# A change to a kernel

A Trainium2 kernel in Tile for eight cores. Each change is traced through the code before it is run; then its result is given, and at the end why.

## The inputs

From the reference program:

~~~python
D_MODEL = 1024
BATCH = 1
SEQ = 512
DEPTH = 2
N_MEM = 256
GROUP_WIDTH = 512
D_MIX = 4 * GROUP_WIDTH
NORM_EPS = 1e-6
RET_HEADS = 4
RET_HEAD_DIM = 128
RET_CHUNK = 128
ROPE_BASE = 10000.0
SSD_HEADS = 8
SSD_HEAD_DIM = 64
SSD_GROUPS = 2
SSD_STATE = 128
SSD_CONV = 4
SSD_CHUNK = 128
SSD_BC = SSD_GROUPS * SSD_STATE
SSD_CONV_DIM = GROUP_WIDTH + 2 * SSD_BC
SSD_NORM_GROUP = GROUP_WIDTH // SSD_GROUPS
DT_MIN = 1e-3
DT_MAX = 1e-1
A_INIT_MIN = 1.0
A_INIT_MAX = 16.0
SB_HEADS = 4
SB_HEAD_DIM = 128
SB_BLOCK = 128
MEM_HEADS = 4
MEM_HEAD_DIM = 128
IN_SIZES = (GROUP_WIDTH, GROUP_WIDTH, GROUP_WIDTH, GROUP_WIDTH,
            SSD_CONV_DIM, GROUP_WIDTH, SSD_HEADS,
            GROUP_WIDTH, GROUP_WIDTH, GROUP_WIDTH, GROUP_WIDTH,
            GROUP_WIDTH, GROUP_WIDTH)
D_IN = sum(IN_SIZES)
kernel_name = 'hymba_style_ret_ssd_stickbreak_mem'
_drawn_inputs = setup_float32
def setup_float32(seed: int = 0) -> dict:
    key = jax.random.key(0)
    ks = jax.random.split(key, 14)
    f32 = jnp.float32
    def gain(k, shape):
        return 1.0 + 0.02 * jax.random.normal(k, shape, f32)
    dt0 = jnp.exp(jax.random.uniform(ks[7], (DEPTH, SSD_HEADS), f32, math.log(DT_MIN), math.log(DT_MAX)))
    return {
        'x': jax.random.normal(ks[0], (BATCH, SEQ, D_MODEL), f32),
        'mem': jax.random.normal(ks[1], (BATCH, N_MEM, D_MODEL), f32),
        'pre_norm_g': gain(ks[2], (DEPTH, D_MODEL)),
        'post_norm_g': gain(ks[3], (DEPTH, D_MODEL)),
        'w_in': jax.random.normal(ks[4], (DEPTH, D_MODEL, D_IN), f32) * D_MODEL ** -0.5,
        'conv_w': jax.random.normal(ks[5], (DEPTH, SSD_CONV, SSD_CONV_DIM), f32) * SSD_CONV ** -0.5,
        'conv_b': 0.02 * jax.random.normal(ks[6], (DEPTH, SSD_CONV_DIM), f32),
        'dt_bias': dt0 + jnp.log(-jnp.expm1(-dt0)),
        'a_log': jnp.log(jax.random.uniform(ks[8], (DEPTH, SSD_HEADS), f32, A_INIT_MIN, A_INIT_MAX)),
        'd_skip': gain(ks[9], (DEPTH, SSD_HEADS)),
        'ssd_norm_g': gain(ks[10], (DEPTH, GROUP_WIDTH)),
        'mem_norm_g': gain(ks[11], (DEPTH, D_MODEL)),
        'w_mem_kv': jax.random.normal(ks[12], (DEPTH, D_MODEL, 2 * GROUP_WIDTH), f32) * D_MODEL ** -0.5,
        'w_out': jax.random.normal(ks[13], (DEPTH, D_MIX, D_MODEL), f32) * D_MIX ** -0.5,
    }
def setup_float32(seed=0):
    import zlib
    import numpy as np
    out = dict(_drawn_inputs(seed))
    spreads = {}
    factors = {'post_norm_g': 2.747, 'd_skip': 5.026, 'ssd_norm_g': 3.499, 'mem_norm_g': 8.0}
    for name, (base, spread) in spreads.items():
        noise = np.random.default_rng([zlib.crc32(name.encode()), seed]).standard_normal(out[name].shape)
        drawn = base * np.exp(spread * noise) if base else spread * noise
        out[name] = jnp.asarray(drawn.astype(out[name].dtype))
    for name, factor in factors.items():
        out[name] = (out[name] * factor).astype(out[name].dtype)
    return out
def setup_inputs():
    return {k: jnp.asarray(v).astype(jnp.bfloat16) for k, v in setup_float32(0).items()}
~~~

## The kernel

This version passes the check below.

~~~python
import math
import numpy as np
import ml_dtypes
import concourse.bass as bass
from concourse import mybir
from contextlib import ExitStack
F32 = mybir.dt.float32
BF = mybir.dt.bfloat16
ACT = mybir.ActivationFunctionType
ALU = mybir.AluOpType
AX = mybir.AxisListType
ENG = mybir.EngineType
GROUPS = [list(range(8))]
NEG = -1.0e30
EPS = 1e-6
SCALE = 128 ** -0.5
OFS = [0, 512, 896, 1152]
def input_shard_spec():
    return {"x": (None, ("core_a", "core_b"), None)}
def _tables():
    bf = ml_dtypes.bfloat16
    d = 128
    inv = 10000.0 ** (-np.arange(0, d, 2, dtype=np.float64) / d)
    t = np.arange(512, dtype=np.float64)
    ang = t[:, None] * inv[None, :]
    cos = np.concatenate([np.cos(ang), np.cos(ang)], 1).T
    sin = np.concatenate([np.sin(ang), np.sin(ang)], 1).T
    g = 1.0 - 2.0 ** (-5.0 - np.arange(4))
    tab = np.zeros((4, 128, 4, 512))
    for h in range(4):
        dk = g[h] ** (256 - t) * SCALE
        dq = g[h] ** (t - 256)
        tab[h, :, 0], tab[h, :, 1] = cos * dk, sin * dk
        tab[h, :, 2], tab[h, :, 3] = cos * dq, sin * dq
    p = np.arange(128)
    rot = np.zeros((128, 128))
    rot[p[64:], p[64:] - 64] = -1.0
    rot[p[:64], p[:64] + 64] = 1.0
    k_, m_ = p[:, None], p[None, :]
    consts = np.stack([
        np.eye(128),
        rot,
        np.where(k_ > m_, -1.0, 0.0),
        -np.ones((128, 128)),
        np.full((128, 128), 1.0 / 128),
        np.where(k_ <= m_, 0.0, NEG),
        np.ones((128, 128)),
        np.where(k_ < m_, 0.0, NEG),
        np.where(k_ <= m_, 1.0, 0.0),
    ], 1)
    cf = np.stack([np.eye(128), np.ones((128, 128))], 1)
    pc = np.zeros((8, 2))
    pc[:4] = (1.0, 1.0 / 128)
    pc[4:] = (SCALE, 0.0)
    return tab.astype(bf), consts.astype(bf), cf.astype(np.float32), pc.astype(np.float32)
def kernel(tc, ins, outs):
    nc = tc.nc
    V, S, G, PE = nc.vector, nc.scalar, nc.gpsimd, nc.tensor
    out = outs[0]
    pid = nc.partition_id()
    half = pid % 2
    pair = pid // 2
    grp = pid // 4
    hd = pid % 4
    tab_n, consts_n, cf_n, pc_n = _tables()
    tab_d = nc.inline_tensor(tab_n, "ropetab")
    consts_d = nc.inline_tensor(consts_n, "constsb")
    cf_d = nc.inline_tensor(cf_n, "constsf")
    pc_d = nc.inline_tensor(pc_n, "percore")
    es = ExitStack()
    cp = es.enter_context(tc.sbuf_pool(name="const", bufs=1))
    wp = es.enter_context(tc.sbuf_pool(name="wts", bufs=1))
    ap = es.enter_context(tc.sbuf_pool(name="act", bufs=1))
    pj = es.enter_context(tc.psum_pool(name="pj", bufs=3))
    ps = es.enter_context(tc.psum_pool(name="ps", bufs=5))
    def pjt(shape, dt=F32):
        return pj.tile(shape, dt, tag="pj", name="pj")
    def pst(shape, dt=F32):
        return ps.tile(shape, dt, tag="ps", name="ps")
    def st(shape, dt, tag, bufs=1):
        return ap.tile(shape, dt, tag=tag, name=tag, bufs=bufs)
    def mm(o, l, r, start=True, stop=True):
        PE.matmul(o, l, r, start=start, stop=stop, skip_group_check=True)
    def act(o, i, f, **kw):
        return S.activation(o, i, f, **kw)
    flight = []
    depth = 3
    def dma(o, i):
        d = nc.sync.dma_start(out=o, in_=i)
        if len(flight) >= depth:
            tc.add_manual_dep(d.ins, flight[-depth].ins.name,
                              mybir.DependencyInfo(mybir.DependencyClass.Sync, mybir.DependencyReason.DATA),
                              reason="bounded prefetch")
        flight.append(d)
        return d
    xf = cp.tile([128, 1024], BF, name="xf")
    nc.sync.dma_start(out=xf[:], in_=ins["x"][0])
    cb = cp.tile([128, 9, 128], BF, name="cb")
    ident, rot, ntri, nones, o128, cmask, ones, smask, kmask = (cb[:, i, :] for i in range(9))
    vec = cp.tile([64, 128], BF, name="vec")
    V.memset(vec[32:64, :], 0.0)
    nc.sync.dma_start(out=vec[0:16, :], in_=ins["pre_norm_g"].rearrange("l (k p) -> (l k) p", p=128))
    WID = dict(z=72, u=128, g=128, gm=128, k=128, q=128, qm=128, v=128, mkv=256)
    W = []
    for l in range(2):
        w = {nm: wp.tile([128, 8, wd], BF, name=f"w_{nm}{l}") for nm, wd in WID.items()}
        w["out"] = [wp.tile([128, 4, 512], BF, name=f"w_o{i}{l}") for i in range(4)]
        W.append(w)
    hcol = grp * 3592 + hd * 128
    def ld(dst, l, col, n):
        dma(dst, ins["w_in"][l][:, bass.ds(col, n)].rearrange("(k p) c -> p k c", p=128))
    def load_zu(l):
        w = W[l]
        ld(w["z"][:, :, 0:64], l, pid * 64 + 3072, 64)
        dma(w["z"][:, :, 64:72], ins["w_in"][l][:, 3584:3592].rearrange("(k p) c -> p k c", p=128))
        ld(w["u"][:, :, 0:64], l, pid * 64 + 2048, 64)
        ld(w["u"][:, :, 64:128], l, pid * 64 + 2560, 64)
    def load_in(l):
        w = W[l]
        ld(w["g"][:], l, hcol + 1536, 128)
        ld(w["gm"][:], l, pair * 128 + 6152, 128)
        if l == 0:
            load_mkv(0)
        ld(w["k"][:], l, hcol + 512, 128)
        if l == 0:
            dma(tab[:], tab_d[bass.ds(hd, 1), :, :, :].rearrange("a p c t -> (a p) c t"))
        ld(w["q"][:], l, hcol, 128)
        ld(w["qm"][:], l, pair * 128 + 5640, 128)
        ld(w["v"][:], l, hcol + 1024, 128)
    def load_mkv(l):
        for q in range(2):
            dma(W[l]["mkv"][:, :, q * 128:(q + 1) * 128],
                ins["w_mem_kv"][l][:, bass.ds(pair * 128 + q * 512, 128)].rearrange("(k p) c -> p k c", p=128))
    def load_out(l):
        for q in (1, 0, 2, 3):
            dma(W[l]["out"][q][:],
                ins["w_out"][l][q * 512:(q + 1) * 512, bass.ds(half * 512, 512)].rearrange("(t p) c -> p t c", p=128))
    memn = cp.tile([128, 2, 1024], BF, name="memn")
    cf = cp.tile([128, 2, 128], F32, name="cf")
    tab = cp.tile([128, 4, 512], BF, name="tab")
    pg = cp.tile([128, 2, 512], BF, name="pg")
    depth = 8
    dma(memn[:], ins["mem"][0].rearrange("(b p) d -> p b d", p=128))
    load_zu(0)
    nc.sync.dma_start(out=vec[32:40, :], in_=ins["ssd_norm_g"].rearrange("l (k p) -> (l k) p", p=128))
    sl = bass.ds(pid * 64, 64)
    nc.sync.dma_start(out=vec[40:48, :].rearrange("r (q c) -> r q c", q=2),
                      in_=ins["conv_w"].rearrange("l k (q c) -> (l k) q c", q=2)[:, :, sl])
    nc.sync.dma_start(out=vec[48:50, :].rearrange("r (q c) -> r q c", q=2),
                      in_=ins["conv_b"].rearrange("l (q c) -> l q c", q=2)[:, :, sl])
    dma(cf[:], cf_d[:, :, :])
    depth = 3
    load_in(0)
    dma(pg[:, 0, :], ins["post_norm_g"][0, bass.ds(half * 512, 512)].partition_broadcast(128))
    load_out(0)
    depth = 2
    load_mkv(1)
    load_zu(1)
    load_in(1)
    dma(pg[:, 1, :], ins["post_norm_g"][1, bass.ds(half * 512, 512)].partition_broadcast(128))
    load_out(1)
    identf, onesf = cf[:, 0, :], cf[:, 1, :]
    sse = cp.tile([128, 1], F32, name="sse")
    ln32 = cp.tile([128, 1], F32, name="ln32")
    epst = cp.tile([128, 1], F32, name="epst")
    ssx = cp.tile([128, 1], F32, name="ssx")
    xs = cp.tile([128, 512], F32, name="xs")
    vt = cp.tile([128, 50], F32, name="vt")
    pgk = cp.tile([128, 2, 4], F32, name="pgk")
    dconv = cp.tile([128, 2, 4, 128], BF, name="dconv")
    sc = cp.tile([128, 3, 2], F32, name="sc")
    nega = cp.tile([128, 2], F32, name="nega")
    dsk = cp.tile([64, 2, 64], BF, name="dsk")
    memT = cp.tile([128, 8, 256], BF, name="memT")
    rmem = cp.tile([128, 2], F32, name="rmem")
    rbc = cp.tile([128, 2, 128], F32, name="rbc")
    kmT = [cp.tile([128, 2, 256], BF, name=f"kmT{l}") for l in range(2)]
    vm = [cp.tile([128, 2, 128], BF, name=f"vm{l}") for l in range(2)]
    def rsqrt(o, i, scale, n=128):
        t = st([128] + list(o.shape[1:]), F32, "rst%d" % o.free_size(), 2)
        act(t[0:n], i, ACT.Ln, scale=scale, bias=epst[0:n, :])
        act(o, t[0:n], ACT.Exp, scale=-0.5)
    def exchange(dsts, srcs, **kw):
        with tc.collective(replica_groups=GROUPS, shared_outs=[d[:] for d in dsts], sems=len(dsts)) as cc:
            ns = [cc.remote_dma_broadcast_einops(d[:], s, remote_sem=rs, **kw) for d, s, rs in zip(dsts, srcs, cc.sems)]
            for d, n, rs in zip(dsts, ns, cc.sems):
                cc.wait_inc(rs, n, acquire=[d[:]])
        return dsts
    def gather(dst, src, pat):
        return exchange([dst], [src], repeat=pat)[0]
    def warm(n):
        p = pst([128, 512])
        for _ in range(n):
            mm(p[:], ident, cbf[:, 0:512])
    cbf = cb[:].rearrange("p a b -> p (a b)")
    def send_hidden(l, r1):
        hn = st([128, 512], BF, "hn", 2)
        V.tensor_scalar(hn[:], xs[:], r1[:], None, ALU.mult)
        tp = pst([128, 4, 128], BF)
        for j in range(4):
            PE.transpose(tp[:, j, :], hn[:, j * 128:(j + 1) * 128], ident)
        mine = [st([128, 2, 128], BF, "mine%d" % c, 2) for c in range(2)]
        for c in range(2):
            V.tensor_tensor(mine[c][:], tp[:, 2 * c:2 * c + 2, :],
                            pgk[:, l, 2 * c:2 * c + 2].unsqueeze(2).to_broadcast([128, 2, 128]), ALU.mult)
        return exchange([st([128, 8, 2, 128], BF, "hT%d" % c) for c in range(2)], [m[:] for m in mine],
                        repeat="R p j r -> S p R j r")
    scal = cp.tile([128, 3, 16], BF, name="scal")
    pc = cp.tile([128, 2], F32, name="pc")
    def setup():
        S.preload_act_table_set("natural_log_exp_and_others")
        S.dma_start(out=cb[:], in_=consts_d[:, :, :])
        S.dma_start(out=vec[16:32, :], in_=ins["mem_norm_g"].rearrange("l (k p) -> (l k) p", p=128))
        V.memset(epst[:], EPS)
        r1 = st([128, 1], F32, "r1", 2)
        act(st([128, 1024], BF, "mb", 1)[:], xf[:], ACT.Square, accum_out=ssx[:])
        rsqrt(r1[:], ssx[:], 1.0 / 1024)
        for i, nm in enumerate(("dt_bias", "a_log", "d_skip")):
            S.dma_start(out=scal[:, i, :], in_=ins[nm].rearrange("l h -> (l h)").partition_broadcast(128))
        V.tensor_scalar(sse[:], ssx[:], 1024 * EPS, None, ALU.add)
        V.memset(ln32[:], math.log(32.0))
        V.tensor_copy(xs[:], xf[:, bass.ds(half * 512, 512)])
        vps = pst([128, 32], BF)
        PE.transpose(vps[:], vec[0:32, :], ident[0:32, 0:32])
        V.tensor_copy(vt[:, 0:32], vps[:])
        warm(2)
        for l in range(2):
            V.tensor_copy(pgk[:, l, :], vt[:, bass.ds(half * 4 + l * 8, 4)])
        return r1
    def setup2(part):
        if part == 0:
            S.dma_start(out=pc[:], in_=pc_d[bass.ds(pid, 1), :].rearrange("a c -> (a c)").partition_broadcast(128))
            for l in range(2):
                V.tensor_copy(sc[:, :, l:l + 1], scal[:, :, bass.ds(pid + l * 8, 1)])
            act(nega[:], sc[:, 1, :], ACT.Exp)
            V.tensor_scalar(nega[:], nega[:], -1.0, None, ALU.mult)
            return
        vps = pst([128, 32], BF)
        PE.transpose(vps[:], vec[32:64, :], ident[32:64, 32:64])
        V.tensor_copy(vt[:, 32:50], vps[:, 0:18])
        conv_diag(0)
    def conv_diag(l):
        for k in range(4):
            V.tensor_scalar(dconv[:, l, k, :], ident, vt[:, 40 + l * 4 + k:41 + l * 4 + k], None, ALU.mult)
    def skip_diag():
        for l in range(2):
            V.tensor_scalar(dsk[:, l, :], ident[0:64, 0:64], sc[0:64, 2, l:l + 1], None, ALU.mult)
        conv_diag(1)
    mss = cp.tile([128, 2], F32, name="mss")
    def mem_prep():
        for b in range(2):
            act(st([128, 1024], BF, "mb", 1)[:], memn[:, b, :], ACT.Square, accum_out=mss[:, b:b + 1])
            for q in range(2):
                tp = pst([128, 4, 128], BF)
                for j in range(4):
                    PE.transpose(tp[:, j, :], memn[:, b, (q * 4 + j) * 128:(q * 4 + j + 1) * 128], ident)
                V.tensor_copy(memT[:, q * 4:(q + 1) * 4, b * 128:(b + 1) * 128], tp[:])
        rsqrt(rmem[:], mss[:], 1.0 / 1024)
    dr = cp.tile([128, 2, 128], F32, name="dr")
    def mem_norm(part):
        if part == 0:
            for b in range(2):
                V.tensor_scalar(dr[:, b, :], identf, rmem[:, b:b + 1], None, ALU.mult)
            return
        rp = pst([128, 2, 128])
        mm(rp[:], onesf, dr[:])
        V.tensor_copy(rbc[:], rp[:])
    mgt = cp.tile([128, 8, 256], BF, name="mg")
    def mem_scale_in(l):
        for k in range(8):
            V.tensor_scalar(mgt[:, k, :], memT[:, k, :], vt[:, 16 + l * 8 + k:17 + l * 8 + k], None, ALU.mult)
    def mem_kv(l):
        mg = mgt
        kp = pjt([128, 256])
        for k in range(8):
            mm(kp[:], W[l]["mkv"][:, k, 0:128], mg[:, k, :], k == 0, k == 7)
        vp = pjt([128, 2, 128])
        for b in range(2):
            for k in range(8):
                mm(vp[:, b, :], mg[:, k, b * 128:(b + 1) * 128], W[l]["mkv"][:, k, 128:256], k == 0, k == 7)
        return kp, vp
    def mem_kv_finish(l, kp, vp):
        kf = st([128, 256], F32, "kf")
        V.tensor_tensor(kf[:], kp[:], rbc[:].rearrange("p b m -> p (b m)"), ALU.mult)
        V.tensor_copy(kmT[l][:, 0, :], kf[:])
        V.tensor_tensor(kmT[l][:, 1, :], kf[:], kmT[l][:, 0, :], ALU.subtract)
        for b in range(2):
            V.tensor_scalar(vm[l][:, b, :], vp[:, b, :], rmem[:, b:b + 1], None, ALU.mult)
    def prep_weights(l):
        wv = W[l]["v"]
        s = st([128, 8], F32, "wvs")
        V.tensor_reduce(s[:], wv[:], AX.X, ALU.add)
        V.tensor_scalar(s[:], s[:], pc[:, 1:2], None, ALU.mult)
        G.tensor_tensor(wv[:], wv[:], s[:].unsqueeze(2).to_broadcast([128, 8, 128]), ALU.subtract)
    def scale_wout(l):
        for t in range(4):
            V.tensor_scalar(W[l]["out"][1][:, t, :], W[l]["out"][1][:, t, :],
                            vt[:, 32 + l * 4 + t:33 + l * 4 + t], None, ALU.mult)
    def layer(l, hT):
        w = W[l]
        kt = [(e * 4 + c * 2 + j, c, e, j) for c in range(2) for e in range(2) for j in range(2)]
        hq = [st([128, 8, 2, 64], BF, "hq%d" % c) for c in range(2)]
        def proj(nm, m, own=False, ks=range(8), p=None):
            n = 256 if own else 512
            p = p or pjt([128, n])
            src = hq if own else hT
            for i in ks:
                k, c, e, j = kt[i]
                mm(p[0:m, :], w[nm][:, k, 0:m], src[c][:, e::2, j, :], i == 0, i == 7)
            return p
        pz = proj("z", 72, ks=range(4), p=pst([128, 512]))
        pu = proj("u", 128, ks=range(4))
        if l:
            gp = proj("g", 128, ks=range(4))
        proj("z", 72, ks=range(4, 8), p=pz)
        if l == 0:
            setup2(0)
        dth = st([72, 2, 512], BF, "dth")
        V.tensor_copy(dth[64:72, 0, :], pz[64:72, :])
        V.tensor_tensor(dth[64:72, 1, :], pz[64:72, :], dth[64:72, 0, :], ALU.subtract)
        proj("u", 128, ks=range(4, 8), p=pu)
        if l == 0:
            gp = proj("g", 128)
        else:
            proj("g", 128, ks=range(4, 8), p=gp)
        dps = pst([128, 4, 8])
        for i in range(4):
            for q in range(2):
                mm(dps[:, i, :], dth[64:72, q, i * 128:(i + 1) * 128], ident[64:72, 64:72], q == 0, q == 1)
        xr = st([128, 515], BF, "xr")
        V.memset(xr[:, 0:3], 0.0)
        V.tensor_copy(xr[:, 3:515], pu[:])
        dtr = st([128, 4, 1], F32, "dtr")
        V.tensor_scalar(dtr[:], dps[:, :, bass.ds(pid, 1)], sc[:, 0, l:l + 1], None, ALU.add)
        dtr = dtr[:].rearrange("p a b -> p (a b)")
        dl = st([128, 4], F32, "dl")
        V.tensor_scalar(dl[:], dtr, 30.0, None, ALU.min)
        if l == 0:
            setup2(1)
        act(dl[:], dl[:], ACT.Exp)
        act(dl[:], dl[:], ACT.Ln, bias=1.0)
        S.preload_act_table_set("silu_and_others")
        def own_rows(c):
            V.tensor_copy(hq[c][:].rearrange("p r j f -> p (r j) f"),
                          hT[c][:, :, :, bass.ds(half * 64, 64)].rearrange("p r j f -> p (r j) f"))
        own_rows(0)
        V.tensor_tensor(dl[:], dl[:], dtr, ALU.max)
        da = st([128, 4], F32, "da")
        V.tensor_scalar(da[:], dl[:], nega[:, l:l + 1], None, ALU.mult)
        dd = st([128, 2, 4], BF, "dd")
        V.tensor_copy(dd[:, 0, :], da[:])
        V.tensor_tensor(dd[:, 1, :], da[:], dd[:, 0, :], ALU.subtract)
        own_rows(1)
        cps = pst([128, 512])
        for k in range(4):
            mm(cps[:], dconv[:, l, k, :], xr[:, k:k + 512], k == 0, k == 3)
        pm = proj("gm", 128, True)
        ac = pst([128, 4])
        for q in range(2):
            mm(ac[:], kmask, dd[:, q, :], q == 0, False)
            for i in range(3):
                mm(ac[:, i + 1:4], ones, dd[:, q, i:i + 1].to_broadcast([128, 3 - i]), False, q == 1 and i == 2)
        xc = st([128, 512], BF, "xc")
        act(xc[:], cps[:], ACT.Silu, bias=vt[:, 48 + l:49 + l])
        bcg = gather(st([64, 8, 512], BF, "bcg"), xc[64:128, :], "R p f -> S p R f")
        am = st([128, 2, 4], F32, "am")
        V.tensor_copy(am[:, 0, :], ac[:])
        V.tensor_scalar(am[:, 1, :], ac[:], -1.0, None, ALU.mult)
        dg = st([128, 4, 128], F32, "dg")
        for i in range(4):
            V.tensor_scalar(dg[:, i, :], identf, am[:, 0, i:i + 1], None, ALU.mult)
        zs = st([64, 512], BF, "zs")
        act(zs[:], pz[0:64, :], ACT.Silu)
        gate = st([128, 512], BF, "gate")
        act(gate[:], gp[:], ACT.Silu)
        kp = proj("k", 128, ks=range(4))
        xtp = pst([128, 4, 64], BF)
        for i in range(4):
            PE.transpose(xtp[:, i, :], xc[0:64, i * 128:(i + 1) * 128], ident[0:64, 0:64])
        xdt = st([128, 4, 64], BF, "xdt")
        V.tensor_tensor(xdt[:], xtp[:], dl[:].unsqueeze(2).to_broadcast([128, 4, 64]), ALU.mult)
        gm = st([128, 256], BF, "gm")
        act(gm[:], pm[:], ACT.Silu)
        S.preload_act_table_set("natural_log_exp_and_others")
        abc = pst([128, 512])
        mm(abc[:], onesf, dg[:].rearrange("p i n -> p (i n)"))
        if l == 0:
            skip_diag()
        dm = st([128, 4, 128], F32, "dm")
        V.tensor_tensor(dm[:], abc[:].rearrange("p (i n) -> p i n", i=4), cmask.unsqueeze(1).to_broadcast([128, 4, 128]), ALU.add)
        proj("k", 128, ks=range(4, 8), p=kp)
        bc = st([128, 2, 512], BF, "bc")
        for q in range(2):
            for e in range(2):
                (V if q else G).tensor_copy(bc[e * 64:(e + 1) * 64, q, :], bcg[:, bass.ds(grp * 2 + (q * 4 + e), 1), :].rearrange("p a f -> p (a f)"))
        L = st([128, 1280], BF, "L")
        kT = st([128, 512], BF, "kT")
        for j in range(4):
            act(L[:, OFS[j]:OFS[j] + 128], dm[:, j, :], ACT.Exp, bias=am[:, 1, j:j + 1])
            if j < 3:
                act(L[:, OFS[j] + 128:OFS[j] + 512 - 128 * j], abc[:, (j + 1) * 128:512], ACT.Exp, bias=am[:, 1, j:j + 1])
            if j == 1:
                act(kT[:], kp[:], ACT.Copy)
        if l == 0:
            mem_norm(1)
            mem_kv_finish(0, *mem_kv(0))
        M = st([128, 1280], BF, "M")
        for j in range(4):
            wd = 512 - 128 * j
            cbp = pjt([128, 512]) if j < 2 else pst([128, 512])
            mm(cbp[:, 0:wd], bc[:, 0, j * 128:(j + 1) * 128], bc[:, 1, j * 128:512])
            V.tensor_tensor(M[:, OFS[j]:OFS[j] + wd], cbp[:, 0:wd], L[:, OFS[j]:OFS[j] + wd], ALU.mult)
        tk = st([128, 2, 512], BF, "rp", 2)
        with tc.If(pid < 4):
            V.tensor_tensor(tk[:, 0, :], kT[:], tab[:, 0, :], ALU.mult)
            V.tensor_tensor(tk[:, 1, :], kT[:], tab[:, 1, :], ALU.mult)
        qp = proj("q", 128)
        qT = st([128, 512], BF, "qT")
        act(qT[:], qp[:], ACT.Copy, scale=pc[:, 0:1])
        yss = pst([64, 512])
        mm(yss[:], dsk[:, l, :], xc[0:64, :], True, False)
        for j in range(4):
            mm(yss[:, j * 128:512], xdt[:, j, :], M[:, OFS[j]:OFS[j] + 512 - 128 * j], False, j == 3)
        if l == 0:
            prep_weights(0)
        oss = st([64, 4, 2, 128], BF, "oss")
        yf = st([64, 512], F32, "yf")
        act(yf[:], yss[:], ACT.Copy)
        G.tensor_tensor(oss[:, :, 0, :], yf[:].rearrange("p (a f) -> p a f", a=4), zs[:].rearrange("p (a f) -> p a f", a=4), ALU.mult)
        G.tensor_copy(oss[:, :, 1, :], oss[:, :, 0, :])
        (rss,) = exchange([st([64, 8, 128], BF, "rss")], [oss[:].rearrange("p a e f -> p (a e) f")], rearrange="R p S f -> S p R f")
        oa = st([128, 4, 2, 192], BF, "oa")
        vv = st([128, 4, 128], BF, "vv")
        qmT = st([128, 2, 256], BF, "qmT")
        pe_ = st([128, 2, 256], BF, "pe_")
        pT = st([128, 2, 256], BF, "pT")
        sm = st([128, 2], F32, "sm")
        mx = st([128, 2], F32, "mx")
        def values(ib=range(4), p=None):
            p = p or pjt([128, 4, 128])
            for i in ib:
                for n, (k, c, e, j) in enumerate(kt):
                    mm(p[:, i, :], hT[c][:, 2 * i + e, j, :], w["v"][:, k, :], n == 0, n == 7)
            return p
        def qm_low(qmp):
            V.scalar_tensor_tensor(qmT[:, 1, :], qmp[:], SCALE, qmT[:, 0, :], ALU.mult, ALU.subtract)
        def mem_logits():
            ml = pjt([128, 2, 256])
            for b in range(2):
                for i, (qa, ka) in enumerate(((0, 0), (0, 1), (1, 0))):
                    mm(ml[:, b, :], qmT[:, qa, b * 128:(b + 1) * 128], kmT[l][:, ka, :], i == 0, i == 2)
            return ml
        def mem_max(ml):
            V.tensor_reduce(mx[:], ml[:], AX.X, ALU.max, negate=True)
        def mem_exp(ml):
            for b in range(2):
                act(pe_[:, b, :], ml[:, b, :], ACT.Exp, bias=mx[:, b:b + 1], accum_out=sm[:, b:b + 1])
        def mem_scale():
            V.reciprocal(sm[:], sm[:])
            for b in range(2):
                V.tensor_scalar(pe_[:, b, :], pe_[:, b, :], sm[:, b:b + 1], None, ALU.mult)
        def mem_t():
            pt = pjt([128, 2, 256], BF)
            for b in range(2):
                for m in range(2):
                    PE.transpose(pt[:, m, b * 128:(b + 1) * 128], pe_[:, b, m * 128:(m + 1) * 128], ident)
            V.tensor_copy(pT[:], pt[:])
        def mem_y():
            ym = pjt([128, 256])
            for m in range(2):
                mm(ym[:], vm[l][:, m, :], pT[:, m, :], m == 0, m == 1)
            V.tensor_tensor(oa[:, :, 0, 128:192], ym[:].rearrange("p (a f) -> p a f", a=4), gm[:].rearrange("p (a f) -> p a f", a=4), ALU.mult)
        sn = st([128, 4, 128], BF, "sn")
        rg = st([128, 2, 128], F32, "rg")
        sq = st([64, 8, 128], BF, "sq")
        def gn_square():
            act(sq[:], rss[:], ACT.Square)
        def gn_sum():
            gs = pst([128, 2, 128])
            for g in range(2):
                for i in range(4):
                    mm(gs[:, g, :], ones[0:64, :], sq[:, g * 4 + i, :], i == 0, i == 3)
            return gs
        def gn_scale(parts):
            for i in parts:
                e, g = i // 2, i % 2
                V.tensor_tensor(sn[e * 64:(e + 1) * 64, g * 2:(g + 1) * 2, :], rss[:, g * 4 + e:g * 4 + 4:2, :],
                                rg[0:64, g:g + 1, :].to_broadcast([64, 2, 128]), ALU.mult)
        def emit(y, f):
            V.tensor_tensor(oa[:, :, 0, 0:128], y.rearrange("p (a f) -> p a f", a=4), f.rearrange("p (a f) -> p a f", a=4), ALU.mult)
            V.tensor_copy(oa[:, :, 1, :], oa[:, :, 0, :])
        def sat(tl, j, lo, n):
            b = 256 if j == 3 else 0
            return tl[min(j, 2)][:, b + lo:b + lo + n]
        rng = {2: (896, 384), 1: (512, 384), 0: (0, 512)}
        def stick():
            lg = [pst([128, 512]), pst([128, 384]), pst([128, 384])]
            for j in (3, 2, 1, 0):
                mm(sat(lg, j, 0, 512 - 128 * j), kT[:, j * 128:(j + 1) * 128], qT[:, j * 128:512], j != 2, False)
                mm(sat(lg, j, 0, 128), ident, smask, False, j != 3)
            qmp = proj("qm", 128, True)
            ex = st([128, 1280], F32, "ex")
            spb = st([128, 1280], BF, "spb")
            lb = st([128, 1280], BF, "lb")
            wt = st([128, 1280], BF, "wt")
            for b in (2, 1, 0):
                a, n = rng[b]
                V.tensor_scalar(ex[:, a:a + n], lg[b][:, 0:n], 30.0, None, ALU.min)
                act(ex[:, a:a + n], ex[:, a:a + n], ACT.Exp)
                act(ex[:, a:a + n], ex[:, a:a + n], ACT.Ln, bias=1.0)
                if b == 2:
                    act(qmT[:, 0, :], qmp[:], ACT.Copy, scale=SCALE)
            qm_low(qmp)
            vp = values(range(2))
            ml = mem_logits()
            values(range(2, 4), vp)
            def sp(b):
                a, n = rng[b]
                V.tensor_tensor(spb[:, a:a + n], lg[b][:, 0:n], ex[:, a:a + n], ALU.max)
                V.scalar_tensor_tensor(lb[:, a:a + n], lg[b][:, 0:n], 30.0, ex[:, a:a + n], ALU.min, ALU.subtract)
            def tail(b):
                js = (3, 2) if b == 2 else (b,)
                for j in js:
                    n = 512 - 128 * j
                    mm(sat(lg, j, 0, n), ntri, spb[:, OFS[j]:OFS[j] + n], j != 2, False)
                    for j2 in range(3, j, -1):
                        n2 = 512 - 128 * j2
                        mm(sat(lg, j, (j2 - j) * 128, n2), nones, spb[:, OFS[j2]:OFS[j2] + n2], False, False)
                    mm(sat(lg, j, 0, n), ident, lb[:, OFS[j]:OFS[j] + n], False, j != 3)
            def weights(b):
                a, n = rng[b]
                act(wt[:, a:a + n], lg[b][:, 0:n], ACT.Exp)
            sp(2)
            V.tensor_tensor(spb[:, 512:896], lg[1][:, 0:384], ex[:, 512:896], ALU.max)
            mem_max(ml)
            V.scalar_tensor_tensor(lb[:, 512:896], lg[1][:, 0:384], 30.0, ex[:, 512:896], ALU.min, ALU.subtract)
            sp(0)
            mem_exp(ml)
            tail(2)
            weights(2)
            tail(1)
            weights(1)
            act(vv[:], vp[:], ACT.Copy)
            gn_square()
            mem_scale()
            mem_t()
            tail(0)
            weights(0)
            gs = gn_sum()
            rsqrt(rg[:], gs[:], 1.0 / 256)
            mem_y()
            y = pst([128, 512])
            for j in (3, 2, 1, 0):
                n = 512 - 128 * j
                mm(y[:, j * 128:512], vv[:, j, :], wt[:, OFS[j]:OFS[j] + n], j == 3, j == 0)
            emit(y[:], gate[:])
            gn_scale(range(4))
            warm(8)
        def retention():
            rt = {}
            def rope(nm, src, b):
                t1 = st([128, 2, 512], BF, "rp", 2)
                V.tensor_tensor(t1[:, 0, :], src[:], tab[:, b, :], ALU.mult)
                V.tensor_tensor(t1[:, 1, :], src[:], tab[:, b + 1, :], ALU.mult)
                return t1
            def rotate(nm, t1):
                r = pst([128, 512])
                mm(r[:], ident, t1[:, 0, :], True, False)
                mm(r[:], rot, t1[:, 1, :], False, True)
                rt[nm] = st([128, 512], BF, nm)
                act(rt[nm][:], r[:], ACT.Copy)
            tq = rope("qr", qT, 2)
            rotate("kr", tk)
            rotate("qr", tq)
            qmp = proj("qm", 128, True)
            act(qmT[:, 0, :], qmp[:], ACT.Copy, scale=SCALE)
            qm_low(qmp)
            sT = st([128, 1280], BF, "wt")
            for j in range(4):
                n = 512 - 128 * j
                s = pst([128, 512])
                mm(s[:, 0:n], rt["kr"][:, j * 128:(j + 1) * 128], rt["qr"][:, j * 128:512])
                V.tensor_tensor(sT[:, OFS[j]:OFS[j] + 128], s[:, 0:128], kmask, ALU.mult)
                if j < 3:
                    act(sT[:, OFS[j] + 128:OFS[j] + n], s[:, 128:n], ACT.Copy)
            ml = mem_logits()
            mem_max(ml)
            mem_exp(ml)
            vp = values()
            gn_square()
            act(vv[:], vp[:], ACT.Copy)
            mem_scale()
            mem_t()
            gs = gn_sum()
            rsqrt(rg[:], gs[:], 1.0 / 256)
            y = pjt([128, 512])
            for j in range(4):
                n = 512 - 128 * j
                mm(y[:, j * 128:512], vv[:, j, :], sT[:, OFS[j]:OFS[j] + n], j == 0, j == 3)
            gn_scale(range(2))
            y2 = st([128, 512], BF, "y2")
            act(y2[:], y[:], ACT.Square)
            mem_y()
            yg = st([128, 512], F32, "yg")
            V.tensor_tensor(yg[:], y[:], gate[:], ALU.mult)
            warm(1)
            vr = pst([128, 512])
            mm(vr[:], o128, y2[:])
            rv = st([128, 512], F32, "rv")
            rsqrt(rv[:], vr[:], 1.0)
            gn_scale(range(2, 4))
            emit(yg[:], rv[:])
            warm(12)
        with tc.If(pid < 4) as cmp:
            retention()
        with cmp.Else():
            stick()
        (r,) = exchange([st([128, 8, 192], BF, "ra")], [oa[:].rearrange("p a e f -> p (a e) f")],
                        rearrange="R p S f -> S p R f")
        if l == 0:
            scale_wout(l)
            mem_scale_in(1)
        rm = st([128, 8, 64], BF, "rm")
        V.tensor_copy(rm[:], r[:, :, 128:192])
        yo = [pst([128, 256]), pst([128, 256])]
        early = [(4 + t, sn[:, t, :]) for t in range(4)]
        late = [(t, r[:, t, 0:128]) for t in range(4)] + [(8 + t, r[:, 4 + t, 0:128]) for t in range(4)]
        late += [(12 + t, rm[:, 2 * t:2 * t + 2, :].rearrange("p a f -> p (a f)")) for t in range(4)]
        for i, (t, lh) in enumerate(early):
            for c in range(2):
                mm(yo[c][:], lh, w["out"][t // 4][:, t % 4, c * 256:(c + 1) * 256], i == 0, False)
        warm(3)
        stats = st([128, 2, 4], F32, "stats", 2)
        t_ = st([128, 512], F32, "yt")
        V.memset(stats[:], 0.0)
        for c in range(2):
            cs = slice(c * 256, (c + 1) * 256)
            for i, (t, lh) in enumerate(late):
                mm(yo[c][:], lh, w["out"][t // 4][:, t % 4, cs], False, i == 11)
            V.tensor_tensor(t_[:, cs], yo[c][:], pg[:, l, cs], ALU.mult)
            act(st([128, 256], BF, "junk", 2)[:], yo[c][:], ACT.Square, accum_out=stats[:, c, 0:1])
            V.scalar_tensor_tensor(st([128, 256], BF, "junk2", 2)[:], xs[:, cs], 2.0, t_[:, cs], ALU.mult, ALU.mult, accum_out=stats[:, c, 2:3])
            V.scalar_tensor_tensor(st([128, 256], BF, "junk2", 2)[:], t_[:, cs], 1.0, t_[:, cs], ALU.mult, ALU.mult, accum_out=stats[:, c, 1:2])
        t = t_
        sg = gather(st([128, 8, 2, 4], F32, "sg"), stats[:], "R p h f -> S p R h f")
        if l == 0:
            kv1 = mem_kv(1)
            warm(14)
        tot = st([128, 4], F32, "tot", 2)
        V.tensor_reduce(tot[:], sg[:, bass.ds(pair * 2, 2), :, :].rearrange("p c h f -> p f (c h)"), AX.X, ALU.add)
        tot = tot[:].unsqueeze(1)
        r = st([128, 1], F32, "rr", 2)
        rsqrt(r[:], tot[:, 0, 0:1], 1.0 / 1024)
        if l == 1:
            xo = st([128, 2, 256], BF, "xo")
            for c in range(2):
                V.scalar_tensor_tensor(xo[:, c, :], t[:, c * 256:(c + 1) * 256], r[:], xs[:, c * 256:(c + 1) * 256], ALU.mult, ALU.add)
            return xo
        u = st([128, 1], F32, "u")
        V.scalar_tensor_tensor(u[:], tot[:, 0, 1:2], r[:], tot[:, 0, 2:3], ALU.mult, ALU.add)
        V.scalar_tensor_tensor(xs[:], t[:], r[:], xs[:], ALU.mult, ALU.add)
        r1 = st([128, 1], F32, "r1", 2)
        ul = st([128, 1], F32, "ul")
        act(ul[:], u[:], ACT.Ln, scale=r[:], bias=sse[:])
        act(r1[:], ul[:], ACT.Exp, scale=-0.5, bias=ln32[:])
        hT = send_hidden(1, r1)
        mem_kv_finish(1, *kv1)
        prep_weights(1)
        scale_wout(1)
        warm(7)
        return hT
    with tc.manual_schedule(engines={ENG.Activation, ENG.DVE, ENG.PE, ENG.Pool}):
        r1 = setup()
        hT = send_hidden(0, r1)
        mem_prep()
        mem_scale_in(0)
        warm(3)
        mem_norm(0)
        hT = layer(0, hT)
        xo = layer(1, hT)
        fin = [st([128, 8, 256], BF, "hT%d" % c) for c in range(2)]
        exchange(fin, [xo[:, c, :] for c in range(2)], repeat="R p f -> S p R f")
        for c in range(2):
            for e in range(2):
                [nc.sync, nc.scalar][e].dma_start(
                    out=out[0].rearrange("(r p) c -> p r c", p=128)[:, :, e * 512 + c * 256:e * 512 + (c + 1) * 256],
                    in_=fin[c][:, e::2, :])
    es.close()
~~~

## The check

Each version is built for the chip and then run in the instruction-level simulator with its race detector on. The run must end, and the outputs must be finite and agree with the reference within bounds. A version can fail by a data race, a semaphore race, a deadlock, NaN or inf, wrong values, a read of memory that it has not written, or a refusal by the build. The simulator fills memory that was never written with NaN and refuses most reads of bytes that still belong to an earlier tile. Tile gives a tile its slot at its first write; tiles of one tag take their slots in the order in which the code first writes them, while other ready work may be reordered; a deadlock over slots is found when the kernel is built.

## Change 1, to the kernel above

~~~diff
--- before.py
+++ after.py
@@ -195,10 +195,11 @@
     cbf = cb[:].rearrange("p a b -> p (a b)")
     def send_hidden(l, r1):
         hn = st([128, 512], BF, "hn", 2)
-        V.tensor_scalar(hn[:], xs[:], r1[:], None, ALU.mult)
         tp = pst([128, 4, 128], BF)
-        for j in range(4):
-            PE.transpose(tp[:, j, :], hn[:, j * 128:(j + 1) * 128], ident)
+        for c in range(2):
+            V.tensor_scalar(hn[:, c * 256:(c + 1) * 256], xs[:, c * 256:(c + 1) * 256], r1[:], None, ALU.mult)
+            for j in (2 * c, 2 * c + 1):
+                PE.transpose(tp[:, j, :], hn[:, j * 128:(j + 1) * 128], ident)
         mine = [st([128, 2, 128], BF, "mine%d" % c, 2) for c in range(2)]
         for c in range(2):
             V.tensor_tensor(mine[c][:], tp[:, 2 * c:2 * c + 2, :],
@@ -213,7 +214,10 @@
         S.dma_start(out=vec[16:32, :], in_=ins["mem_norm_g"].rearrange("l (k p) -> (l k) p", p=128))
         V.memset(epst[:], EPS)
         r1 = st([128, 1], F32, "r1", 2)
-        act(st([128, 1024], BF, "mb", 1)[:], xf[:], ACT.Square, accum_out=ssx[:])
+        sx = st([128, 2], F32, "sx")
+        act(st([128, 1024], BF, "mb", 1)[:, 0:512], xf[:, 0:512], ACT.Square, accum_out=sx[:, 0:1])
+        V.scalar_tensor_tensor(st([128, 512], BF, "hn", 2)[:], xf[:, 512:1024], 1.0, xf[:, 512:1024], ALU.mult, ALU.mult, accum_out=sx[:, 1:2])
+        V.tensor_tensor(ssx[:], sx[:, 0:1], sx[:, 1:2], ALU.add)
         rsqrt(r1[:], ssx[:], 1.0 / 1024)
         for i, nm in enumerate(("dt_bias", "a_log", "d_skip")):
             S.dma_start(out=scal[:, i, :], in_=ins[nm].rearrange("l h -> (l h)").partition_broadcast(128))
@@ -315,6 +319,11 @@
         proj("z", 72, ks=range(4, 8), p=pz)
         if l == 0:
             setup2(0)
+        def own_rows(c):
+            V.tensor_copy(hq[c][:].rearrange("p r j f -> p (r j) f"),
+                          hT[c][:, :, :, bass.ds(half * 64, 64)].rearrange("p r j f -> p (r j) f"))
+        own_rows(0)
+        own_rows(1)
         dth = st([72, 2, 512], BF, "dth")
         V.tensor_copy(dth[64:72, 0, :], pz[64:72, :])
         V.tensor_tensor(dth[64:72, 1, :], pz[64:72, :], dth[64:72, 0, :], ALU.subtract)
@@ -340,17 +349,12 @@
         act(dl[:], dl[:], ACT.Exp)
         act(dl[:], dl[:], ACT.Ln, bias=1.0)
         S.preload_act_table_set("silu_and_others")
-        def own_rows(c):
-            V.tensor_copy(hq[c][:].rearrange("p r j f -> p (r j) f"),
-                          hT[c][:, :, :, bass.ds(half * 64, 64)].rearrange("p r j f -> p (r j) f"))
-        own_rows(0)
         V.tensor_tensor(dl[:], dl[:], dtr, ALU.max)
         da = st([128, 4], F32, "da")
         V.tensor_scalar(da[:], dl[:], nega[:, l:l + 1], None, ALU.mult)
         dd = st([128, 2, 4], BF, "dd")
         V.tensor_copy(dd[:, 0, :], da[:])
         V.tensor_tensor(dd[:, 1, :], da[:], dd[:, 0, :], ALU.subtract)
-        own_rows(1)
         cps = pst([128, 512])
         for k in range(4):
             mm(cps[:], dconv[:, l, k, :], xr[:, k:k + 512], k == 0, k == 3)
@@ -399,11 +403,10 @@
             act(L[:, OFS[j]:OFS[j] + 128], dm[:, j, :], ACT.Exp, bias=am[:, 1, j:j + 1])
             if j < 3:
                 act(L[:, OFS[j] + 128:OFS[j] + 512 - 128 * j], abc[:, (j + 1) * 128:512], ACT.Exp, bias=am[:, 1, j:j + 1])
-            if j == 1:
-                act(kT[:], kp[:], ACT.Copy)
         if l == 0:
             mem_norm(1)
             mem_kv_finish(0, *mem_kv(0))
+        V.tensor_copy(kT[:], kp[:])
         M = st([128, 1280], BF, "M")
         for j in range(4):
             wd = 512 - 128 * j
@@ -510,14 +513,15 @@
                 act(ex[:, a:a + n], ex[:, a:a + n], ACT.Ln, bias=1.0)
                 if b == 2:
                     act(qmT[:, 0, :], qmp[:], ACT.Copy, scale=SCALE)
+            def sp(b):
+                a, n = rng[b]
+                V.tensor_tensor(spb[:, a:a + n], lg[b][:, 0:n], ex[:, a:a + n], ALU.max)
+                V.scalar_tensor_tensor(lb[:, a:a + n], lg[b][:, 0:n], 30.0, ex[:, a:a + n], ALU.min, ALU.subtract)
+            sp(2)
             qm_low(qmp)
             vp = values(range(2))
             ml = mem_logits()
             values(range(2, 4), vp)
-            def sp(b):
-                a, n = rng[b]
-                V.tensor_tensor(spb[:, a:a + n], lg[b][:, 0:n], ex[:, a:a + n], ALU.max)
-                V.scalar_tensor_tensor(lb[:, a:a + n], lg[b][:, 0:n], 30.0, ex[:, a:a + n], ALU.min, ALU.subtract)
             def tail(b):
                 js = (3, 2) if b == 2 else (b,)
                 for j in js:
@@ -530,10 +534,8 @@
             def weights(b):
                 a, n = rng[b]
                 act(wt[:, a:a + n], lg[b][:, 0:n], ACT.Exp)
-            sp(2)
-            V.tensor_tensor(spb[:, 512:896], lg[1][:, 0:384], ex[:, 512:896], ALU.max)
+            sp(1)
             mem_max(ml)
-            V.scalar_tensor_tensor(lb[:, 512:896], lg[1][:, 0:384], 30.0, ex[:, 512:896], ALU.min, ALU.subtract)
             sp(0)
             mem_exp(ml)
             tail(2)
@@ -541,21 +543,22 @@
             tail(1)
             weights(1)
             act(vv[:], vp[:], ACT.Copy)
-            gn_square()
             mem_scale()
-            mem_t()
             tail(0)
             weights(0)
-            gs = gn_sum()
-            rsqrt(rg[:], gs[:], 1.0 / 256)
+            mem_t()
             mem_y()
             y = pst([128, 512])
             for j in (3, 2, 1, 0):
                 n = 512 - 128 * j
                 mm(y[:, j * 128:512], vv[:, j, :], wt[:, OFS[j]:OFS[j] + n], j == 3, j == 0)
+            gn_square()
             emit(y[:], gate[:])
+            warm(2)
+            gs = gn_sum()
+            rsqrt(rg[:], gs[:], 1.0 / 256)
             gn_scale(range(4))
-            warm(8)
+            warm(6)
         def retention():
             rt = {}
             def rope(nm, src, b):
@@ -622,25 +625,30 @@
             mem_scale_in(1)
         rm = st([128, 8, 64], BF, "rm")
         V.tensor_copy(rm[:], r[:, :, 128:192])
-        yo = [pst([128, 256]), pst([128, 256])]
+        CS = [slice(0, 320), slice(320, 512)]
+        yo = [pst([128, 320]), pst([128, 192])]
         early = [(4 + t, sn[:, t, :]) for t in range(4)]
         late = [(t, r[:, t, 0:128]) for t in range(4)] + [(8 + t, r[:, 4 + t, 0:128]) for t in range(4)]
         late += [(12 + t, rm[:, 2 * t:2 * t + 2, :].rearrange("p a f -> p (a f)")) for t in range(4)]
         for i, (t, lh) in enumerate(early):
             for c in range(2):
-                mm(yo[c][:], lh, w["out"][t // 4][:, t % 4, c * 256:(c + 1) * 256], i == 0, False)
+                mm(yo[c][:], lh, w["out"][t // 4][:, t % 4, CS[c]], i == 0, False)
         warm(3)
         stats = st([128, 2, 4], F32, "stats", 2)
         t_ = st([128, 512], F32, "yt")
         V.memset(stats[:], 0.0)
         for c in range(2):
-            cs = slice(c * 256, (c + 1) * 256)
+            cs = CS[c]
+            n = cs.stop - cs.start
             for i, (t, lh) in enumerate(late):
                 mm(yo[c][:], lh, w["out"][t // 4][:, t % 4, cs], False, i == 11)
             V.tensor_tensor(t_[:, cs], yo[c][:], pg[:, l, cs], ALU.mult)
-            act(st([128, 256], BF, "junk", 2)[:], yo[c][:], ACT.Square, accum_out=stats[:, c, 0:1])
-            V.scalar_tensor_tensor(st([128, 256], BF, "junk2", 2)[:], xs[:, cs], 2.0, t_[:, cs], ALU.mult, ALU.mult, accum_out=stats[:, c, 2:3])
-            V.scalar_tensor_tensor(st([128, 256], BF, "junk2", 2)[:], t_[:, cs], 1.0, t_[:, cs], ALU.mult, ALU.mult, accum_out=stats[:, c, 1:2])
+            act(st([128, n], BF, "junk%d" % c)[:], yo[c][:], ACT.Square, accum_out=stats[:, c, 0:1])
+            V.scalar_tensor_tensor(st([128, n], BF, "jv%d" % c)[:], xs[:, cs], 2.0, t_[:, cs], ALU.mult, ALU.mult, accum_out=stats[:, c, 2:3])
+            if c == 0:
+                act(st([128, n], BF, "junk%d" % c)[:], t_[:, cs], ACT.Square, accum_out=stats[:, c, 1:2])
+            else:
+                V.scalar_tensor_tensor(st([128, n], BF, "jv%d" % c)[:], t_[:, cs], 1.0, t_[:, cs], ALU.mult, ALU.mult, accum_out=stats[:, c, 1:2])
         t = t_
         sg = gather(st([128, 8, 2, 4], F32, "sg"), stats[:], "R p h f -> S p R h f")
         if l == 0:
~~~

### Trace

1. Hunks, in diff order.
 - `send_hidden`: the `hn` scaling is split into two 256-column halves, interleaved with the transposes into one `tp` bank.
 - `setup`: the square sum is split. ACT takes columns 0:512, V takes 512:1024, into a new tile `sx` [128,2]; V adds them into `ssx`. Tag `hn` gains one user.
 - `layer`: `own_rows` (both `hq` tiles) moves up before `dth`.
 - `kT`: the copy from the pj tile `kp` moves from ACT inside the j loop to V after `mem_kv_finish`.
 - `stick`: `sp(2)` moves up and `sp(1)` replaces two lines. `gn_square`, `mem_t`, `gn_sum` and the rsqrt move later, and `warm(8)` becomes `warm(2)` and `warm(6)`.
 - Output: the column split becomes 320/192, with tags `junk0/1` and `jv0/1`, and one square moves to ACT.

2. `send_hidden`. For c=0, V writes `hn[:, 0:256]` and PE transposes j=0,1. For c=1, V writes 256:512 and PE transposes j=2,3. Does any transpose read an unwritten column? j=1 reads 128:256 and j=2 reads 256:384, each after its half. V writes only SBUF here, while PE writes `tp`; the two `mine` reads of `tp` come after all four transposes in code, and the bank dependency orders them.

3. `setup`, statistics. `accum_out=sx[:, 0:1]` comes from ACT and `accum_out=sx[:, 1:2]` from V. Could an accumulator add onto unwritten bytes? The earlier code wrote `ssx` with `accum_out` and no memset, and `mss` likewise, so the accumulator output is a plain write. Both columns are written before `V.tensor_tensor(ssx[:], sx[:, 0:1], sx[:, 1:2], ALU.add)`. Coverage is 512+512=1024 columns, matching the `1.0 / 1024` scale. `ssx` is written before both the rsqrt and the `sse` line. The two SBUF inputs of each new V instruction start in partition 0, so the quadrant hang does not arise.

4. `setup`, tag `hn`, 2 slots. First writes go: scratch in setup, `send_hidden(0)`, `send_hidden(1)`. The third takes the first slot. The scratch has no reader, so it is released after its one V write; all the writers are V. No cycle forms.

5. `own_rows`. Its sources are `hT[c]`, received by the exchange, with `half` defined at the top. `hq` has one slot per tag; in layer 1 its first write must follow the layer 0 readers, which are `proj("gm",…,True)` and `proj("qm",…,True)` on PE. Both precede layer 1 in code, and none of them waits on a layer 1 V instruction. The first reader in a layer, `pm = proj("gm", 128, True)`, still comes after both copies. V now waits for `hT[1]` before `dth`, but `pz` already needs `hT[1]` through `ks=range(4, 8)`.

6. `kT` and pj slots (3), layer 0. Order of first writes: `pu`, `gp`, `pm`, `kp`, mem K, mem V, `cbp` 0, `cbp` 1, `qp`. `kp` takes the slot of `pu` after the `xr` copy. Mem K and mem V take those of `gp` and `pm`, freed by the ACT writes of `gate` and `gm`, both earlier in ACT order. With `kp` held longer, all three slots are occupied when `cbp` 0 wants one. Is that a deadlock? `mem_kv_finish` on V reads mem K and mem V, then `V.tensor_copy(kT[:], kp[:])` reads `kp`; none of these needs `cbp`. All three free before V reaches the `M` loop. In layer 1 the mem tiles `kv1` were consumed by `mem_kv_finish(1, *kv1)` before the layer, so there is more room.

7. `kT` readers. They are `tk` in the If and `rope`'s peers, plus PE in `stick`; all follow the copy. V reading PSUM and writing a bf16 SBUF tile is legal. `kT`'s previous-layer PE readers precede it. The read of `kp` follows `proj("k", …, range(4, 8))`, so its accumulation is complete.

8. `stick`, V values. `sp(2)` needs `lg[2]` with both the j=3 and j=2 groups and `ex[:, 896:1280]`; all of them are emitted above it, and the first trip of `for b in (2, 1, 0)` makes that `ex` part. Then `qm_low` reads `qmp` and `qmT[:, 0]`, written in the b==2 trip. `sp(1)` uses a=512, n=384, exactly the two removed lines. `tail(2)`, which rewrites `lg[2]`, still follows the `sp(2)` reads. Thus the intermediate numbers are unchanged.

9. `stick`, pj slots: `qmp`, `vp`, `ml`, `pt`, `ym`. `pt` needs `qmp`'s slot, freed by `qm_low`; `ym` needs one freed by `mem_exp(ml)` or by the `vv` copy. Both come earlier in ACT order than anything waiting on `pt`. V reaches the `pT` copy after `mem_scale`; PE reaches `mem_t` after `tail(0)`, which needs `sp(0)`, already earlier on V.

10. `stick`, ps slots (5): three `lg`, `y`, first `warm`, `gs`, second `warm`. `y` and the first `warm` use the two remaining slots, freed by the `yf` copy and the `M` multiplies. `gs` takes an `lg` slot released by `weights(b)`, or the warm slot, whose tile has no reader. `gn_square` then runs on ACT after `weights(0)`, `gn_sum` reads `sq` after it, rsqrt reads `gs`, and `gn_scale` reads `rg` last. `emit` needs neither; `mem_y` fills `oa[:, :, 0, 128:192]` before `emit` copies it. `rss` arrives through the acquired wait of its exchange, which does not depend on `emit`. `sn` is still written before `early`.

11. `stick`, accumulation bits. `gs` runs group g=0 completely, then g=1 with start, in one bank; clearing the bits leaves finished data alone, as the Trainium skill's PSUM page says that `first_mm` clears bits and not data. `y` starts with j==3 over columns 384:512; the j=2,1,0 matmuls then overwrite fresh columns and add to old ones, as before.

12. Output split. `yo` shapes 320 and 192 fp32 are 1280 and 768 bytes, each within a 2 KiB bank. Slices 0:320 and 320:512 cover 512 columns of `pg`, `xs`, `t_` and the weights once. `early` and `late` both use CS. The statistics are summed over h in `tot`, so unequal halves cannot matter; `xo` reads `t_` by 256 columns after both halves are written.

13. `stats`. Every column is set by the memset, then columns 0,1,2 of each half are written. `stats[:, 0, 1:2]` now comes from ACT on `t_[:, 0:320]`, after V writes that range; V's c=1 write is disjoint. `junk0` and `jv1` are first written twice per layer with one slot each, always by the same engine and without readers, so no cross-engine cycle appears.

14. Space, bytes per partition padded to 32: weights 71936, const pool 34176. The act pool adds to 105984: among its parts, scratch `junk0/1` and `jv0/1` give 640+384+640+384=2048, equal to the old 4×512, and `sx` adds 32. The total is 212096 against about 212,800, leaving about 700. Growth is only 32 bytes, so space closes.

15. Weighing. No fault was found. The riskiest new access is the later V read of `kp` while all three pj slots are held; it closes because `V.tensor_copy(kT[:], kp[:])` stands ahead of the `M` loop and waits on nothing allocated later. The forecast is a pass, with only rounding-level changes to values.

Verdict before the run: it passes the check (chance of passing: 90 in 100).

### Result

The version passed the check.

## Why change 1 passed

A near version read memory that it had not written, or went out of bounds:

~~~text
concourse.bass_interp.WorkerFailure: Worker process crashed during simulation: 5 (exit code 1), 6 (exit code 1), 7 (exit code 1), 8 (exit code 1)
Worker 5 raised RuntimeError: Attempt to read data for sbuf tensor qmT_553 (id: 105) accessed memory that's uninitialized
(The other workers' errors are in this exception's `raised`, and on stderr.)
~~~

From that version to this one:

~~~diff
--- before.py
+++ after.py
@@ -514,11 +514,13 @@
                 if b == 2:
                     act(qmT[:, 0, :], qmp[:], ACT.Copy, scale=SCALE)
-            vp = values(range(2))
-            ml = mem_logits()
-            values(range(2, 4), vp)
             def sp(b):
                 a, n = rng[b]
                 V.tensor_tensor(spb[:, a:a + n], lg[b][:, 0:n], ex[:, a:a + n], ALU.max)
                 V.scalar_tensor_tensor(lb[:, a:a + n], lg[b][:, 0:n], 30.0, ex[:, a:a + n], ALU.min, ALU.subtract)
+            sp(2)
+            qm_low(qmp)
+            vp = values(range(2))
+            ml = mem_logits()
+            values(range(2, 4), vp)
             def tail(b):
                 js = (3, 2) if b == 2 else (b,)
@@ -533,6 +535,4 @@
                 a, n = rng[b]
                 act(wt[:, a:a + n], lg[b][:, 0:n], ACT.Exp)
-            sp(2)
-            qm_low(qmp)
             sp(1)
             mem_max(ml)
~~~

In `stick`, `mem_logits` multiplies by both halves of `qmT`: the pairs `((0, 0), (0, 1), (1, 0))` give `qmT[:, 0, …]` and `qmT[:, 1, …]`. ACT writes half 0 in the `b == 2` trip; only `qm_low` writes half 1. The easiest break was to place the moved `sp(2)` so that `qm_low` goes past that read.

This version puts `sp(2)`, then `qm_low(qmp)`, then `vp = values(range(2))` and `ml = mem_logits()`. The write is traced first, so the matmul depends on it.

The near version had `ml = mem_logits()` above `sp(2)` and `qm_low(qmp)`. A read written earlier gets no dependency on a write written later. Its message, "sbuf tensor qmT_553 … uninitialized", names that tile; half 1 is the likely part, as half 0 was written above. Workers 5 to 8 failed, which fits the four cores of the `cmp.Else()` arm; `retention` calls `qm_low(qmp)` before `mem_logits`. The rule, that a read must follow its write in the code, is the code's order plus the check's refusal of unwritten bytes.

The other moves hold too: `kp` is copied before the `M` loop asks for a pj slot, and `rg` is written before `gn_scale`. A run on a chip: not run.

The trace in hindsight. The forecast was right. Step 8 covers the deciding place: it shows `qm_low` finding its inputs, but does not say that `mem_logits` must come after it, so the closest break goes unnamed. Step 7 is false in "rope's peers": `rope` is called only with `qT`; `kT` is read by the two `tk` multiplies and by the logit matmuls in `stick`. Step 3 rested partly on a guess: its precedents `ssx` and `mss` are ACT accumulators, while the earlier V accumulators wrote `stats` after a memset. The pass settles, in the simulator, that V's unseeded `sx[:, 1:2]` is sound. Step 14 recounts exactly: 71936 + 34176 + 105984 = 212096, leaving about 700. The pass also settles the slot doubts of steps 6, 9 and 10.

To carry over. When work is moved earlier or later among helpers that share a tile, list each half of the tile that a helper reads and check that the call writing that half stands above it in the code.
